# A change to a kernel

A Trainium2 kernel in raw Bass. Each change is traced through the code before it is run; then its result is given, and at the end why.

## The inputs

From the reference program:

~~~python
D_MODEL = 1024
BATCH = 1
SEQ = 256
DEPTH = 2
GRID_W = 64
CTX_LEN = 256
Q_BLOCK = 128
EPS = 1e-6
ROPE_BASE = 10000.0
N_MOD = 6
SC_WIDTH = D_MODEL // 2
SC_IN = 3 * SC_WIDTH
SC_KERNEL = 3
MLA_V = 128
MLA_NOPE = 128
MLA_ROPE = 64
MLA_HEADS = (D_MODEL - SC_WIDTH) // MLA_V
MLA_Q_RANK = 3 * D_MODEL // 8
MLA_KV_RANK = D_MODEL // 4
EVEN_IN = SC_IN + MLA_Q_RANK + MLA_KV_RANK + MLA_ROPE
MLA_SCALE = (MLA_NOPE + MLA_ROPE) ** -0.5
DIFF_WIDTH = 3 * D_MODEL // 4
DIFF_HEAD = 64
DIFF_HEADS = DIFF_WIDTH // (2 * DIFF_HEAD)
DIFF_SCALE = DIFF_HEAD ** -0.5
FNET_WIDTH = D_MODEL - DIFF_WIDTH
FNET_GROUPS = 4
FNET_GROUP_DIM = FNET_WIDTH // FNET_GROUPS
ODD_IN = 3 * DIFF_WIDTH + FNET_WIDTH
D_FF = ((8 * D_MODEL // 3 + 127) // 128) * 128
N_EXPERTS = 8
TOP_K = 2
kernel_name = 'hybrid_diffusion_conv_mla_diffattn_fnet_moe'
_drawn_inputs = setup_inputs
def setup_inputs(seed: int = 0) -> dict:
    key = jax.random.key(seed)
    ks = iter(list(jax.random.split(key, 32)))
    ne, no = (DEPTH + 1) // 2, DEPTH // 2
    D, F, E = D_MODEL, D_FF, N_EXPERTS
    def nrm(shape, std):
        return std * jax.random.normal(next(ks), shape, jnp.float32)
    def gain(shape):
        return 1.0 + nrm(shape, 0.02)
    return {
        'x': nrm((BATCH, SEQ, D), 1.0),
        'c': nrm((BATCH, D), 1.0),
        'ctx': nrm((BATCH, CTX_LEN, D), 1.0),
        'c_ctx': nrm((D,), 1.0),
        'ev_mod_w': nrm((ne, D, N_MOD * D), 0.5 * D ** -0.5),
        'ev_mod_b': nrm((ne, N_MOD * D), 0.02),
        'ev_norm_g': gain((ne, 4, D)),
        'ev_w_in': nrm((ne, D, EVEN_IN), D ** -0.5),
        'ev_conv_w': nrm((ne, SC_KERNEL, SC_WIDTH), SC_KERNEL ** -0.5),
        'ev_q_norm_g': gain((ne, MLA_Q_RANK)),
        'ev_w_uq': nrm((ne, MLA_Q_RANK, MLA_HEADS * (MLA_NOPE + MLA_ROPE)), MLA_Q_RANK ** -0.5),
        'ev_kv_norm_g': gain((ne, MLA_KV_RANK)),
        'ev_w_ukv': nrm((ne, MLA_KV_RANK, MLA_HEADS * (MLA_NOPE + MLA_V)), MLA_KV_RANK ** -0.5),
        'ev_w_out': nrm((ne, D, D), D ** -0.5),
        'ev_ffn_gate': nrm((ne, D, F), D ** -0.5),
        'ev_ffn_up': nrm((ne, D, F), D ** -0.5),
        'ev_ffn_down': nrm((ne, F, D), F ** -0.5),
        'od_mod_w': nrm((no, D, N_MOD * D), 0.5 * D ** -0.5),
        'od_mod_b': nrm((no, N_MOD * D), 0.02),
        'od_norm_g': gain((no, 4, D)),
        'od_w_in': nrm((no, D, ODD_IN), D ** -0.5),
        'od_lambda': nrm((no, 4, DIFF_HEAD), 0.1),
        'od_subln_g': gain((no, 2 * DIFF_HEAD)),
        'od_w_out': nrm((no, D, D), D ** -0.5),
        'od_router': nrm((no, D, E), D ** -0.5),
        'od_exp_gate': nrm((no, E, D, F), D ** -0.5),
        'od_exp_up': nrm((no, E, D, F), D ** -0.5),
        'od_exp_down': nrm((no, E, F, D), F ** -0.5),
    }
def setup_inputs(seed=0):
    import zlib
    import numpy as np
    out = dict(_drawn_inputs(seed))
    spreads = {}
    factors = {'ev_q_norm_g': 4.879, 'ev_kv_norm_g': 7.227, 'od_subln_g': 4.159}
    for name, (base, spread) in spreads.items():
        noise = np.random.default_rng([zlib.crc32(name.encode()), seed]).standard_normal(out[name].shape)
        drawn = base * np.exp(spread * noise) if base else spread * noise
        out[name] = __import__('jax').numpy.asarray(drawn.astype(out[name].dtype))
    for name, factor in factors.items():
        out[name] = (out[name] * factor).astype(out[name].dtype)
    return out
~~~

## The kernel

This version passes the check below. Parts that the changes do not touch are left out, as marked.

~~~python
import math
from contextlib import ExitStack
import concourse.bass as bass
import numpy as np
from concourse import mybir
ALU = mybir.AluOpType
ACT = mybir.ActivationFunctionType
AX = mybir.AxisListType
F32 = mybir.dt.float32
F32R = mybir.dt.float32r
I32 = mybir.dt.int32
P = 128
D = 1024
KD = D // P
# ... lines 15 to 18 left out
NE = 8
# ... lines 20 to 40 left out
SLOTS = 11
SPLITS = 3
# ... lines 43 to 67 left out
for _n, _w in (("cond", 16), ("mod_b0", 96), ("mod_b1", 96), ("norm0", 64), ("norm1", 64), ("conv", 12),
               ("qn", QR), ("kvn", KVR), ("subln", 1), ("lam", 4), ("router", 64)):
# ... lines 70 to 142 left out
TURN = {q: (g + 1) % 11 for q, (kind, g, _) in enumerate(ORDER) if kind == "d" and g != 8}
# ... lines 144 to 149 left out
def build(nc, x_d, vec_d, cst_d, rope_d, dft_d, uq_d, ukv_d, w_d, out_d):
# ... lines 151 to 153 left out
    with ExitStack() as ctx:
# ... lines 155 to 161 left out
        ps = ctx.enter_context(nc.psum_tensor("ps", [P, 8, 512], F32))
# ... lines 163 to 170 left out
        cst = sb("cst", [P, 5, P])
        ident, ones, tri, iota, rot = (cst[:, i, :] for i in range(5))
# ... lines 173 to 248 left out
        router = vc("router").rearrange("p (k e) -> p k e", k=KD)
        lower = vc("mod_b0", 0, 64).rearrange("p (a b) -> p a b", a=NE)
        router_shift, shift_logits = vc("mod_b0", 64, 72), vc("mod_b0", 72, 80)
# ... lines 252 to 255 left out
        L, ex, picked, rank = eight(16), eight(32), eight(48), eight(64)
        top, neg_top, ex_sum, tok_rinv, gate_first, gate_last = (small[:, at:at + 2] for at in (10, 12, 14, 80, 82, 84))
# ... lines 258 to 265 left out
        def turned(t, a, b):
            bank, first = (2 * t, 0) if a < 4 else (2 * t + 1, 4) if a < 6 else (7 - 3 * t, 6)
            return ps[:, bank, (a - first) * P:(b - first) * P]
# ... lines 269 to 299 left out
        def _(sp):
            sp.dma_start(vec[:, :], vec_d).then_inc(vecs_loaded, 16)
            for p, (kind, i) in enumerate(RING):
                if p == 1:
                    sp.dma_start(cst[:, :, :], cst_d).then_inc(sem("cst_loaded"), 16)
# ... lines 305 to 364 left out
        def _(act):
            chain = [0]
            def link(ins):
                chain[0] += 1
                ins.then_inc(sem("act_chain"), 1)
# ... lines 370 to 441 left out
            for p in range(WIN):
# ... lines 443 to 446 left out
                bank = 2 * (p % 2)
# ... lines 448 to 450 left out
                act.activation(dst[0], ps[:, bank, :], ACT.Copy)
                act.activation(dst[1], ps[:, bank + 1, :], ACT.Copy).then_inc(evac_act, 1)
# ... lines 453 to 470 left out
            def attention(name, units, exp, out, begun=None):
                s_ = lambda k: sem(f"{name}_{k}")
                for i in range(len(units) + 3):
# ... lines 474 to 480 left out
                    if 2 <= i <= len(units) + 1:
# ... lines 482 to 486 left out
                        pt, bank = (pt_e, 2) if name == "mla" else (pt_o, 4)
                        act.activation(pt[:, u % 2, 0:n], ps[:, bank + u % 2, 0:n], ACT.Copy).then_inc(s_("pt"), 1)
# ... lines 489 to 498 left out
            def out_e(u):
                h, j, _, _ = units[u]
# ... lines 501 to 596 left out
            def project(p):
                act.wait_ge(w_used, M_OIN + p + 1)
                bank = evac_banks(("i", p))[0]
                if p == OIN_F:
                    act.activation(f_o[:, :, :], ps[:, bank:bank + 2, 0:TL], ACT.Copy).then_inc(evac_act, 1)
                elif p >= OIN_V:
                    c = (p - OIN_V) * 256
                    act.activation(v_o[:, :, c:c + 256],
                                   ps[:, bank:bank + 2, :].rearrange("p b (t n) -> p (b t) n", t=2),
                                   ACT.Copy).then_inc(evac_act, 1)
                elif p >= OIN_K:
                    j = 2 * (p - OIN_K)
                    act.activation(k_o[:, j:j + 2, :], ps[:, bank:bank + 2, :], ACT.Copy).then_inc(evac_act, 1)
                else:
                    act.activation(q_o[:, 2 * p:2 * p + 2, :], ps[:, bank:bank + 2, 0:TL], ACT.Copy, scale=-DIFF_SCALE).then_inc(evac_act, 1)
# ... lines 612 to 659 left out
            def exp_o(i):
                for m in range(2):
                    ins = act.activation(pr_o[:, i % 2, m, :], ps[:, 2 * ((i + 1) % 2) + m, :], ACT.Exp,
                                         bias=small[:, 16 + 2 * i + m:17 + 2 * i + m], scale=-1.0,
                                         accum_out=small[:, 40 + 2 * i + m:41 + 2 * i + m])
                return ins
            def out_o(u):
                h, j, _, _ = ounits[u]
# ... lines 668 to 697 left out
            for p in range(4):
# ... lines 699 to 703 left out
                bank = evac_banks(("t", p))[0]
                squares(N_OY, lambda k: ps[:, bank + k % 2, 0:TL], chunks=(2 * p, 2 * p + 1))
                for k in (2 * p, 2 * p + 1):
                    ins = act.activation(y_o[:, k, :], ps[:, bank + k % 2, 0:TL], ACT.Copy, scale=scl[:, 1, 1, k, 0:1])
                ins.then_inc(evac_act, 1)
# ... lines 709 to 716 left out
            act.activation(tok_rinv, tok_sum, ACT.Ln, bias=eps[:, 0:1], scale=1.0 / D).then_inc(sem("tok_ln"), 1)
            act.wait_ge(sem("tok_ln"), 1)
            act.activation(tok_rinv, tok_rinv, ACT.Exp, scale=-0.5).then_inc(sem("tok_root"), 1)
            act.wait_ge(sem("tok_root"), 1)
            for t, h in tok_parts:
                for a, b in ss_parts[h:2 * h + 1]:
                    ins = act.activation(plain_part(t, a, b), by_pairs(turned(t, a, b)), ACT.Copy, scale=tok_rinv[:, t:t + 1])
                ins.then_inc(sem("tok_f32"), 1)
            act.wait_ge(sem("top_ready"), 1)
            for t in range(2):
                act.activation(ex[:, t, :], L[:, t, :], ACT.Exp, bias=neg_top[:, t:t + 1]).then_inc(sem("ex_ready"), 1)
# ... lines 728 to 747 left out
            def experts(no):
                at = Pass(no)
                def split_next(e, j):
                    J = at.J + j
# ... lines 752 to 823 left out
        def _(dve):
            chain = [0]
            def link(ins):
                chain[0] += 1
                ins.then_inc(sem("dve_chain"), 1)
                dve.wait_ge(sem("dve_chain"), chain[0])
            done = [0]
            def split(upto):
                while done[0] <= min(upto, MAIN - 1):
                    s = done[0]
                    for h in range(2):
                        dve.wait_ge(w_hi, 2 * s + h + 1)
                        ins = dve.tensor_tensor(wl[:, s % SPLITS, half(h)], slot(ring_slot("main", s))[:, half(h)],
                                                wh[:, s % SPLITS, half(h)].bitcast(F32), ALU.subtract)
                    ins.then_inc(w_lo, 1)
# ... lines 839 to 842 left out
            def counted(n, k, ins):
                assert T_AT[n, k] == turned[0]
                turned[0] += 1
                ins.then_inc(t_ready, 1)
# ... lines 847 to 941 left out
            for p in range(WIN + 1):
# ... lines 943 to 955 left out
                bank = 2 * (p % 2)
                dve.tensor_copy(tmp[p % 2], ps[:, bank, :]).then_inc(sem("c_copied"), 1)
                dve.wait_ge(sem("c_copied"), p - 1)
                dve.tensor_tensor(cu[:, p - 2, :, 1:257], ps[:, bank + 1, :].rearrange("p (s t) -> p s t", s=2),
# ... lines 960 to 976 left out
            def rotate(dst, turned, w, signal, buf, heads):
                t = tmp[buf][0:w, 0:heads * TL].rearrange("p (h t) -> p h t", h=heads)
                for h in range(heads):
                    dve.tensor_tensor(t[:, h, :], turned[:, h, :], sinb[0:w, :], ALU.mult)
                    ins = dve.tensor_tensor(dst[:, h, :], dst[:, h, :], cosb[0:w, :], ALU.mult)
                link(ins)
# ... lines 983 to 990 left out
            def attention(name, units, scale, scaled, out, begun=None):
                s_ = lambda k: sem(f"{name}_{k}")
# ... lines 993 to 1022 left out
            def out_e(u):
                h, j, _, _ = units[u]
# ... lines 1025 to 1074 left out
            link(dve.tensor_tensor(weighed, router, mod1[:, 24:24 + KD, 0:1].broadcast_to([P, KD, NE]), ALU.mult))
# ... lines 1076 to 1103 left out
                    if k is not None:
                        if k >= 2:
                            dve.wait_ge(res_done, RES_BEFORE[n] + k - 1)
                        normed(n, y2_e[:, k, cols], tmp[k % 2][:, cols], k)
                    before = (k if k is not None else chunks[-1] + 1) - 1
                    if before in chunks:
                        residual_add(n, 0, 3, before, tmp[before % 2][:, cols])
            inverse(N_EFL)
            sub_residual(N_EFL, range(KD))
            inverse(N_EFC)
            sub_residual(N_EFC, range(2))
            modulate(N_O1L)
            sub_residual(N_EFC, range(2, 4))
            split(M_OIN + 2)
            sub_residual(N_EFC, range(4, KD))
            dve.wait_ge(res_done, 4 * KD)
            dve.memset(small[:, 9:10], 0.0).then_inc(sem("y2_used"), 1)
            split(M_OIN + 3)
            def beside(k):
                if k == 4:
                    split(M_OIN + 4)
            modulate(N_O1C, beside)
            dve.wait_ge(sem("mod_cols"), N_MOD // JOINT)
            take_modulation(1, GAP_MODS - MOD_LAYER0, N_MOD - MOD_LAYER0)
            link(scale_pre(1, 2, 32))
            link(dve.tensor_tensor(router, router, scl[:, 1, 2, :, 0:1].broadcast_to([P, KD, NE]), ALU.mult))
            scale_post(1, 3, 40).then_inc(sem("last_scales"), 1)
            for p in range(OIN_F, OIN):
                split(M_OIN + p + 2)
                if p == 5:
                    dve.wait_ge(sem("shift_logits"), 1)
                    dve.tensor_copy(shift_logits, ps[:, 6, 0:NE]).then_inc(sem("shift_taken"), 1)
                t = p - OIN_F
                if t < 6:
                    dve.wait_ge(sem("orope_ps"), t + 1)
                    dst = q_o[:, 2 * t:2 * t + 2, :] if t < 3 else k_o[:, 2 * t - 6:2 * t - 4, 0:TL]
                    rotate(dst, ps[:, 4 + (t + 1) % 2, :].rearrange("p (h t) -> p h t", h=2), P, sem("orope_done"), t % 2, 2)
            def four_low():
                dve.wait_ge(sem("four_hi"), 1)
                dve.tensor_tensor(al[:, 6:8, 0:TL], ps[:, 6, :].rearrange("p (a b) -> p a b", a=2),
                                  ah[:, 6:8, 0:TL].bitcast(F32), ALU.subtract).then_inc(sem("four_lo"), 1)
            ounits = diff_units()
            def scaled_o(i):
                at = 40 + 2 * i
                first, second = (pr_o[:, i % 2, m, :] for m in range(2))
                link(dve.tensor_scalar(second, second, small[:, at + 1:at + 2], small[:, 7:8], ALU.mult, ALU.mult))
                return dve.scalar_tensor_tensor(out=first, in0=first, scalar=small[:, at:at + 1], in1=second, op0=ALU.mult, op1=ALU.add)
            attention("diff", ounits, 1.0, scaled_o, lambda u: None, four_low)
            for h in range(DH + 1):
                if h % 2 == 0 and h < DH:
                    dve.wait_ge(sem("oroot"), h // 2 + 1)
                if h < DH:
                    dve.scalar_tensor_tensor(out=o_o[:, h, :], in0=o_o[:, h, :], scalar=small[:, 8:9],
                                             in1=o_rinv[:, h, :], op0=ALU.mult, op1=ALU.mult).then_inc(sem("o_ready"), 1)
                if h:
                    dve.wait_ge(sem("o_hi"), h)
                    dve.tensor_tensor(al[:, h - 1, 0:TL], o_o[:, h - 1, :], ah[:, h - 1, 0:TL].bitcast(F32), ALU.subtract
                                      ).then_inc(sem("o_lo"), 1)
            split(M_OOUT + 3)
            def first_split(j):
                for h in range(2):
                    dve.wait_ge(w_hi, 2 * (MAIN + j) + h + 1)
                    ins = dve.tensor_tensor(wl[:, j, half(h)], slot(j)[:, half(h)], wh[:, j, half(h)].bitcast(F32), ALU.subtract)
                ins.then_inc(w_lo, 1)
            first_split(0)
            first_split(1)
            dve.wait_ge(evac_act, evacs(("t", 3), "act"))
            inverse(N_OY)
            pair = lambda v: v.rearrange("p (a b) -> p a b", a=2)
            for p in range(KD // 2):
                if p >= 2:
                    dve.wait_ge(res_done, RES_BEFORE[N_OY] + p - 1)
                two = slice(2 * p, 2 * p + 2)
                counted(N_OY, p, dve.tensor_tensor(pair(tmp[p % 2]), y_o[:, two, :], rinv[:, None, 0:TL].broadcast_to([P, 2, TL]), ALU.mult))
                dve.wait_ge(t_ready, T_AT[N_OY, p] + 1)
                dve.tensor_tensor(x[:, two, 0:TL], x[:, two, 0:TL], pair(tmp[p % 2]), ALU.add).then_inc(res_done, 1)
            dve.wait_ge(sem("tok_squared"), 2 * len(ss_parts))
            dve.tensor_reduce(tok_sum, tok_ss, AX.X, ALU.add).then_inc(sem("tok_summed"), 1)
            dve.wait_ge(sem("logits_ps"), 1)
            dve.wait_ge(sem("tok_root"), 1)
            for t in range(2):
                ins = dve.scalar_tensor_tensor(out=L[:, t, :], in0=ps[:, 5 + t, 0:NE], scalar=tok_rinv[:, t:t + 1], in1=shift_logits,
                                               op0=ALU.mult, op1=ALU.add)
            link(ins)
            link(dve.tensor_reduce(top, L, AX.X, ALU.max))
            dve.tensor_scalar(neg_top, top, -1.0, None, ALU.mult).then_inc(sem("top_ready"), 1)
            pairs = [P, 2, NE, NE]
            other, own = L[:, :, None, :].broadcast_to(pairs), L[:, :, :, None].broadcast_to(pairs)
            ahead, equal = (t2[:, at:at + 128].rearrange("p (t a b) -> p t a b", t=2, a=NE) for at in (0, 128))
            dve.tensor_tensor(ahead, other, own, ALU.is_gt)
            link(dve.tensor_tensor(equal, other, own, ALU.is_equal))
            link(dve.tensor_tensor(equal, equal, lower[:, None, :, :].broadcast_to(pairs), ALU.mult))
            link(dve.tensor_tensor(ahead, ahead, equal, ALU.add))
            link(dve.tensor_reduce(rank, ahead, AX.X, ALU.add))
            dve.tensor_scalar(picked, rank, 1.5, None, ALU.is_lt).then_inc(sem("mask_ready"), 1)
            dve.wait_ge(sem("rank_ps"), 1)
            link(dve.scalar_tensor_tensor(out=flat(rank), in0=ps[:, 6, 16:32], scalar=1.0, in1=flat(picked), op0=ALU.add, op1=ALU.mult))
            for t in range(2):
                ins = dve.tensor_scalar(sel[:, t, :], iota, rank[:, t, 0:1], -1.0, ALU.subtract, ALU.is_equal)
            ins.then_inc(sem("sel_ready"), 1)
            dve.wait_ge(sem("rank_ps"), 2)
            dve.tensor_reduce(cnt[:, :], ps[:, 5, 32:40], AX.X, ALU.max).then_inc(sem("count_ready"), 1)
            tok_rows = lambda t: tok[:, t, :].rearrange("p (a n) -> p a n", a=4)
            def scaled_tokens():
                dve.wait_ge(sem("rows_spread"), 16 * 2)
                for t in range(2):
                    dve.wait_ge(sem("tok_f32"), 3 + t)
                    dve.tensor_tensor(tok_rows(t), plain_tok[t], scale_rows, ALU.mult).then_inc(sem("tok_scaled"), 1)
            def shifted_tokens():
                for t in range(2):
                    dve.wait_ge(sem("tok_scaled"), t + 1)
                    dve.tensor_tensor(tok_rows(t), tok_rows(t), shift_rows, ALU.add).then_inc(sem("tok_shifted"), 1)
            def places():
                dve.wait_ge(sem("ex_ready"), 2)
                by_expert = [P, 2, NE]
                link(dve.tensor_tensor(ex, ex, picked, ALU.mult))
                link(dve.tensor_reduce(ex_sum, ex, AX.X, ALU.add))
                link(dve.reciprocal(ex_sum, ex_sum))
                link(dve.tensor_tensor(ex, ex, ex_sum[:, :, None].broadcast_to(by_expert), ALU.mult))
                link(dve.scalar_tensor_tensor(out=L, in0=iota[:, None, 0:NE].broadcast_to(by_expert), scalar=float(SLOTS_OF), in1=picked,
                                              op0=ALU.mult, op1=ALU.mult))
                link(dve.tensor_tensor(L, L, rank, ALU.add))
                dve.tensor_reduce(row_max, L, AX.X, ALU.max)
                link(dve.tensor_reduce(row_sum, L, AX.X, ALU.add))
                dve.tensor_scalar(rows_of[:, 2:4], row_max, -1.0, None, ALU.add)
                dve.scalar_tensor_tensor(out=rows_of[:, 0:2], in0=row_sum, scalar=-1.0, in1=row_max, op0=ALU.add, op1=ALU.subtract
                                         ).then_inc(sem("rows_ready"), 1)
                for t in range(2):
                    ins = dve.tensor_scalar(back_sel[:, t, :], iota, rank[:, t, NE - 1:NE], -1.0, ALU.subtract, ALU.is_equal)
                link(ins)
                for t in range(2):
                    ins = dve.tensor_scalar(back_sel[:, t, :], back_sel[:, t, :], ex[:, t, NE - 1:NE], None, ALU.mult)
                ins.then_inc(sem("back_sel"), 1)
                link(dve.tensor_tensor(L, L, row_max[:, :, None].broadcast_to(by_expert), ALU.is_equal))
                link(dve.tensor_tensor(L, L, ex, ALU.mult))
                link(dve.tensor_reduce(gate_last, L, AX.X, ALU.add))
                link(dve.tensor_tensor(ex, ex, L, ALU.subtract))
                dve.memset(half_ss, 0.0).then_inc(sem("y_ready"), 1)
                dve.tensor_reduce(gate_first, ex, AX.X, ALU.add).then_inc(sem("gates_ready"), 1)
            dve.wait_ge(sem("count_ready"), 1)
            most = dve.value_load(cnt[0:1, 0:1], min_val=0, max_val=TL)
            summed_rows = [0]
            def sum_rows(count):
                dve.wait_ge(sem("gates_ready"), 1)
                dve.wait_ge(sem("rows_back"), 16 * 4 * count)
                for t in range(2):
                    dve.tensor_scalar(first_row[:, t, :], first_row[:, t, :], gate_first[:, t:t + 1], None, ALU.mult
                                      ).then_inc(sem("rows_summed"), 1)
                for t in range(2):
                    dve.wait_ge(sem("rows_summed"), summed_rows[0] + t + 1)
                    dve.scalar_tensor_tensor(out=last_row[:, t, :], in0=last_row[:, t, :], scalar=gate_last[:, t:t + 1],
                                             in1=first_row[:, t, :], op0=ALU.mult, op1=ALU.add).then_inc(sem("rows_summed"), 1)
                summed_rows[0] += 4
            def first_gathered():
                for h in range(2):
                    dve.wait_ge(sem("first_xe_h"), h + 1)
                    remainder(xe_first, h).then_inc(sem("first_xe_l"), 1)
            def remainder(v, h):
                part = slice(4 * h, 4 * h + 4)
                return dve.tensor_tensor(flat(xel[:, part, :]), v[h], flat(xeh[:, part, :]).bitcast(F32), ALU.subtract)
            def gathered(count):
                dve.wait_ge(sem("xe_h"), count)
                dve.tensor_tensor(flat(xel[:, :, :]), ps[:, 6:8, :].rearrange("p a b -> p (a b)"), flat(xeh[:, :, :]).bitcast(F32),
                                  ALU.subtract).then_inc(sem("xe_l"), 1)
            def experts(no):
                at = Pass(no)
                def split_next(e, j):
                    J = at.J + j
                    for h in range(2):
                        dve.wait_ge(w_hi, 2 * PER_EXPERT * e + (2 * (MAIN + J) + h + 1))
                        ins = dve.tensor_tensor(wl[:, J % SPLITS, piece_half(h)], slot(J % SLOTS)[:, piece_half(h)],
                                                wh[:, J % SPLITS, piece_half(h)].bitcast(F32), ALU.subtract)
                    ins.then_inc(w_lo, 1)
# ... lines 1277 to 1352 left out
        def _(pool):
# ... lines 1354 to 1359 left out
            for n in range(2 * NE):
                pool.dma_start(sent[n * P:(n + 1) * P, :], zeros).then_inc(sem("rows_cleared"), 16)
                pool.dma_start(back[n * P:(n + 1) * P, :], zeros).then_inc(sem("rows_cleared"), 16)
            pool.wait_ge(sem("last_scales"), 1)
            pool.wait_ge(w_used, M_OIN + OIN)
            for n, columns in enumerate((scl[:, 1, 2, :, 0], mod1[:, 24:24 + KD, 0])):
                pool.dma_start(flat_rows[n].rearrange("(k p) -> p k", p=P), columns, allow_slow_non_contiguous=True).then_inc(sem("rows_flat"), 16)
            pool.wait_ge(sem("rows_flat"), 16 * 2)
            for n, dst in enumerate((scale_rows, shift_rows)):
                pool.dma_start(dst, flat_rows[n:n + 1, :].rearrange("o (a n) -> o a n", a=4).broadcast_to([P, 4, TL])).then_inc(sem("rows_spread"), 16)
            pool.wait_ge(sem("rows_spread"), 16 * 2)
            rows = lambda c: bass.IndirectOffsetOnAxis(ap=rows_of[:, c:c + 1], axis=0)
            pool.wait_ge(sem("rows_ready"), 1)
            pool.wait_ge(sem("tok_shifted"), 2)
            pool.wait_ge(sem("rows_cleared"), 16 * 4 * NE)
            for c in range(SENT):
                pool.indirect_dma_start(sent[:, :], rows(c), tok[:, c % 2, :], None).then_inc(sem("rows_moved"), 16)
            pool.wait_ge(sem("rows_moved"), 16 * SENT)
            pool.wait_ge(sem("first_ps"), 2)
            def keep(e, at):
                pool.wait_ge(sem("y_ready"), e + (at.done + 2))
                pool.dma_start(back[bass.ds(SLOTS_OF * e + P * at.no, P), :].rearrange("s (a f) -> s a f", a=4), y
                               ).then_inc(sem("rows_moved"), 16)
            def experts(no):
                at = Pass(no)
                def fetch(e, after):
                    if after is not None:
                        pool.wait_ge(sem("xe_ps"), after)
                    pool.dma_start(came, sent[bass.ds(SLOTS_OF * e + P * no, P), :].rearrange("s (a f) -> s a f", a=4)
                                   ).then_inc(sem("came"), 16)
                if no:
                    fetch(0, at.done - 1)
                fetch(1, at.done if no else None)
                with pool.Fori(0, NE - 2) as e:
                    keep(e, at)
                    fetch(e + 2, e + (at.done + 1))
                keep(NE - 2, at)
            def fetch_rows():
                for c in range(4):
                    pool.indirect_dma_start((first_row, last_row)[c // 2][:, c % 2, :], None, back[:, :], rows(c)
                                            ).then_inc(sem("rows_back"), 16)
            pool.wait_ge(sem("count_ready"), 1)
            most = pool.value_load(cnt[0:1, 0:1], min_val=0, max_val=TL)
            experts(0)
            pool.wait_ge(sem("rows_moved"), 16 * (SENT + NE - 1))
            pool.wait_ge(w_lo, MAIN + PIECES - SLOTS + 2)
            fetch_rows()
            with pool.If(most > P):
                pool.wait_ge(sem("y_rest"), 1)
                keep(NE - 1, Pass(0))
                pool.wait_ge(sem("rows_moved"), 16 * (SENT + NE))
                experts(1)
                pool.wait_ge(sem("y_rest"), 2)
                keep(NE - 1, Pass(1))
                pool.wait_ge(sem("rows_moved"), 16 * (SENT + 2 * NE))
                pool.wait_ge(sem("rows_back"), 16 * 4)
                fetch_rows()
        @block.tensor
        def _(pe):
            def mm3(out, lh, ll, rh, rl, start, stop):
                pe.matmul(out, lh, rh, start=start, stop=False)
                pe.matmul(out, lh, rl, start=False, stop=False)
                return pe.matmul(out, ll, rh, start=False, stop=stop)
            summed = [0]
            def sum_square(n, k, parts=1, first=None, last=None):
                j = SQ_AT[n, k]
                assert j == summed[0]
                summed[0] += 1
                count = {N_Q: QR, N_KV: KVR, N_EYL: 4, N_EYC: 4}.get(n, KD)
                cols = cols_of(n)
                W = cols.stop - cols.start
                if k == 0 and sums_free(n):
                    pe.wait_ge(root_ready, sums_free(n))
                pe.wait_ge(sq_ready, j + 1)
                for i in range(parts):
                    mm = pe.matmul(ps[:, bank_of(n), 0:W], ones, sq[:, j % 2, i * W:(i + 1) * W], start=(k == 0 and i == 0),
                                   stop=(k == count - 1 and i == parts - 1))
                mm.then_inc(ssq_done, 1)
# ... lines 1438 to 1443 stand in the diff
                    if p:
                        sum_squares(n, (2 * p - 2, 2 * p - 1))
                sum_squares(n, (6, 7))
            def mod_piece(n):
                q, j = divmod(n, JOINT)
                pe.wait_ge(*ring_landed("mod", n))
                if j == 0 and q >= 2:
                    pe.wait_ge(sem("mod_rows"), q - 1)
                w = slot(ring_slot("mod", n))
                for k in range(KD):
                    at = 32 * (k % 4)
                    mm = pe.matmul(ps[at:at + 32, 6 + q % 2, 0:256], cond_columns(k, j), w[:, k * 256:(k + 1) * 256],
                                   start=(j == 0 and k < 4), stop=(j == JOINT - 1 and k >= 4))
                mm.then_inc(mod_used, 1)
            def mod_cols(q):
                pe.wait_ge(sem("mod_rows"), q + 1)
                at = 256 + 48 * (JOINT * q // MOD_LAYER0) + 4 * JOINT * (q % (MOD_LAYER0 // JOINT) // 2)
                out = ps[:, 6 + q % 2, at:at + 4 * JOINT].rearrange("p (j c s) -> p j c s", c=2, s=2)
                for c in range(2):
                    mm = pe.matmul(out[:, :, c, :], mod_row(q)[:, c * P:(c + 1) * P], pick_rows, start=True, stop=True)
                mm.then_inc(sem("mod_cols"), 1)
            def claim(e):
                older = [max([v for v in EVACS[:EVAC_AT[e]] if b in evac_banks(v)], key=EVAC_AT.get, default=None)
                         for b in evac_banks(e)]
                for who, taken in (("act", evac_act), ("dve", evac_dve)):
                    counts = [evacs(v, who) for v in older if v and evac_by(v) == who]
                    if counts:
                        pe.wait_ge(taken, max(counts))
            def half_piece(s, bank, h, ready=None, between={}):
                b = s % SPLITS
                cols = slice(h * TL, (h + 1) * TL)
                order = [(c, k) for k in range(KD) for c in range(2)] if ready else [(c, k) for c in range(2) for k in range(KD)]
                for n, (c, k) in enumerate(order):
                    if ready and c == 0:
                        ready(k)
                    at = k * 256 + c * P
                    opens, closes = (n == 0, n == 2 * KD - 1) if ready else (k == 0, k == KD - 1)
                    mm = mm3(ps[:, bank, c * TL:(c + 1) * TL], wh[:, b, at:at + P], wl[:, b, at:at + P],
                             ah[:, k, cols], al[:, k, cols], opens, closes)
                    if (c, k) in between:
                        between[c, k]()
                    if n == 2 * KD - 1:
                        mm.then_inc(w_used if h else sem("half_used"), 1)
            def piece(s, W, first=None, widths=(P, P), tokens=False, half_way=None):
                pe.wait_ge(w_lo, s + 1)
                claim(main_evac(s))
                bank = evac_banks(main_evac(s))[0]
                b = s % SPLITS
                if tokens:
                    for t in range(4):
                        if t == 2 and half_way:
                            half_way()
                        for k in range(KD):
                            mm = mm3(ps[:, bank + t // 2, (t % 2) * 256:(t % 2) * 256 + 256],
                                     ah[:, k, t * P:(t + 1) * P], al[:, k, t * P:(t + 1) * P],
                                     wh[:, b, k * 256:(k + 1) * 256], wl[:, b, k * 256:(k + 1) * 256],
                                     k == 0, k == KD - 1)
                else:
                    order = [(c, k) for k in range(KD) for c in range(2)] if first else [(c, k) for c in range(2) for k in range(KD)]
                    for c, k in order:
                        if first and c == 0:
                            first(k)
                        at = k * 256 + c * P
                        mm = mm3(ps[:, bank + c, 0:W], wh[:, b, at:at + P], wl[:, b, at:at + P],
                                 ah[:, k, 0:W], al[:, k, 0:W], k == 0, k == KD - 1)
                mm.then_inc(w_used, 1)
            pe.wait_ge(cond_ready, 1)
            mod_piece(0)
            mod_piece(1)
            pe.wait_ge(sem("cst_loaded"), 16)
            pe.wait_ge(sem("lam_prod"), 1)
            pe.matmul(ps[:, 5, 0:2], ones[0:64, :], small[0:64, 0:2], start=True, stop=True).then_inc(sem("lam_sums"), 1)
            pe.wait_ge(sem("pick_ready"), 1)
            def filler(n):
                mod_piece(n)
                if n % JOINT == 1 and n > JOINT:
                    mod_cols(n // JOINT - 1)
            filler(2)
            for n in range(3, MOD_FIRST):
# ... lines 1523 to 1563 left out
            def attention(name, units, scores, pv, pr, filler, begun=0, ahead=0, paired=False):
                s_ = lambda k: sem(f"{name}_{k}")
# ... lines 1566 to 1677 left out
            sum_squares(N_EFC, range(2, KD))
            sum_squares(N_O1L)
            mod_piece(GAP_MODS + 1)
            mod_piece(GAP_MODS + 2)
            pe.wait_ge(sem("y2_dve"), 4)
            def turn(t):
                src = q_o[:, 2 * t:2 * t + 2, :] if t < 3 else k_o[:, 2 * t - 6:2 * t - 4, 0:TL]
                pe.wait_ge(evac_act, evacs(("i", t if t < 3 else t - 3 + OIN_K), "act"))
                if t >= 2:
                    pe.wait_ge(sem("orope_done"), t - 1)
                else:
                    pe.wait_ge(root_ready, ROOT_AT[N_O1C] + 1)
                pe.matmul(ps[:, 4 + (t + 1) % 2, :], rot, src, start=True, stop=True).then_inc(sem("orope_ps"), 1)
            def latent_chunk(k):
                pe.wait_ge(mod_lo, MOD_BEFORE[N_O1L] + k + 1)
                if k in (2, 5):
                    filler(GAP_MODS + 2 + (k + 1) // 3)
            def context_sum(k):
                if 2 <= k < 6:
                    sum_square(N_O1C, k + 2)
            def context_chunk(k):
                pe.wait_ge(mod_lo, MOD_BEFORE[N_O1C] + k + 1)
            ounits = diff_units()
            def scores_o(i):
                h, j, n, _ = ounits[i]
                for m in range(2):
                    mm = pe.matmul(ps[:, 2 * ((i + 1) % 2) + m, :], q_o[64 * m:64 * m + 64, h, j * P:(j + 1) * P],
                                   k_o[64 * m:64 * m + 64, h, :], start=True, stop=True)
                return mm
            def first_scores():
                pe.wait_ge(evac_act, evacs(("i", 8), "act"))
                pe.wait_ge(sem("orope_done"), 4)
                scores_o(0).then_inc(sem("diff_scores"), 1)
            for p in range(OIN):
                piece(M_OIN + p, T if OIN_K <= p < OIN_V else TL, {0: latent_chunk, 2: context_sum, OIN_K: context_chunk}.get(p), tokens=p >= OIN_V,
                      half_way=first_scores if p == OIN - 1 else None)
                if p == 1:
                    sum_squares(N_O1C, range(4))
                if p < 3:
                    filler(GAP_MODS + 5 + p)
                if p == 3:
                    mod_cols(11)
                if OIN_F <= p < OIN_F + 6:
                    turn(p - OIN_F)
                if p == 4:
                    pe.wait_ge(sem("router_shift"), 1)
                    pe.wait_ge(sem("last_scales"), 1)
                    pe.matmul(ps[:, 6, 0:NE], ones, router_shift, start=True, stop=True).then_inc(sem("shift_logits"), 1)
                if p == 7:
                    pe.wait_ge(sem("dftc_loaded"), 16)
                    pe.wait_ge(sem("dftt_loaded"), 16)
                    pe.wait_ge(evac_act, evacs(("i", OIN_F), "act"))
                    pe.wait_ge(sem("shift_taken"), 1)
                    for t in range(2):
                        for c in range(2):
                            mm = pe.matmul(ps[:, 6 + t, c * 256:(c + 1) * 256], f_o[:, c, t * P:(t + 1) * P], dftc, start=True, stop=True)
                    mm.then_inc(sem("four_ps"), 1)
            pe.wait_ge(sem("four_mid"), 1)
            for c in range(2):
                for n in range(4):
                    t, part = n // 2, n % 2
                    mm = pe.matmul(ps[:, 6, c * TL:(c + 1) * TL], mid[:, 2 * t + c, part * P:(part + 1) * P],
                                   dftt[:, 2 * t + part, :], start=(n == 0), stop=(n == 3))
            mm.then_inc(sem("four_ps"), 1)
            pe.wait_ge(evac_act, evacs(("i", OIN - 1), "act"))
            pe.wait_ge(sem("orope_done"), 6)
            def head_sums(n):
                pe.wait_ge(sem("osq_ready"), n + 1)
                pe.matmul(ps[:, HEAD_SUMS[n], :], ones, o_sq[:, 2 * n:2 * n + 2, :], start=True, stop=True).then_inc(sem("ossq_done"), 1)
            def early_norms(i):
                if i == 2:
                    pe.wait_ge(sem("four_lo"), 1)
                if i == len(ounits) + 1:
                    pe.wait_ge(sem("diff_exp"), len(ounits))
                    for n in range(DH // 2 - 1):
                        head_sums(n)
            attention("diff", ounits, scores_o, lambda u, b: v_o[:, b, ounits[u][0] * P:(ounits[u][0] + 1) * P],
                      lambda u, b: pr_o[:, u % 2, 0, b * P:(b + 1) * P], early_norms, 1, 1)
            pe.wait_ge(sem("diff_out"), len(ounits))
# ... lines 1757 to 1762 stand in the diff
                for t in range(2):
                    mm = pe.transpose(turned(t, k, k + 1), x[:, k, t * P:(t + 1) * P], ident)
                if k + 1 in [b for _, b in ss_parts]:
                    mm.then_inc(sem("tok_ps"), 1)
# ... lines 1767 to 1772 stand in the diff
            pe.matmul(ps[:, 6, 24:32], ones, both[:, 0:8], start=False, stop=True).then_inc(sem("rank_ps"), 1)
            pe.matmul(ps[:, 5, 32:40], ones, both[:, 0:8], start=True, stop=False)
            pe.matmul(ps[:, 5, 32:40], ones, both[:, 8:16], start=False, stop=True).then_inc(sem("rank_ps"), 1)
            def first_gather():
                pe.wait_ge(sem("sel_ready"), 1)
                for h in range(2):
                    for k in range(4 * h, 4 * h + 4):
                        for t in range(2):
                            if k == 4 * h:
                                pe.wait_ge(sem("tok_f32"), 2 * h + t + 1)
                            mm = pe.matmul(ps[:, 6 + h, (k % 4) * P:(k % 4 + 1) * P], plain_tok[t][:, k // 2, (k % 2) * P:(k % 2 + 1) * P], sel[:, t, :],
                                           start=(t == 0), stop=(t == 1))
                    mm.then_inc(sem("first_ps"), 1)
            def gather(count):
                pe.wait_ge(sem("came"), 16 * count)
                for k in range(KD):
                    mm = pe.transpose(ps[:, 6 + k // 4, (k % 4) * P:(k % 4 + 1) * P], came[:, k // 2, (k % 2) * P:(k % 2 + 1) * P], ident)
                mm.then_inc(sem("xe_ps"), 1)
            first_gather()
            pe.wait_ge(sem("count_ready"), 1)
            most = pe.value_load(cnt[0:1, 0:1], min_val=0, max_val=TL)
            def experts(no):
                at = Pass(no)
                def gate_up(J, g, half, e):
                    b = J % SPLITS
                    pe.wait_ge(w_lo, PER_EXPERT * e + (MAIN + J + 1))
                    for k in range(4):
                        kk = 4 * half + k
                        mm = mm3(ps[:, g % 2, :], xeh[:, kk, :], xel[:, kk, :], wh[:, b, k * 512:(k + 1) * 512],
                                 wl[:, b, k * 512:(k + 1) * 512], kk == 0, kk == KD - 1)
                    mm.then_inc(w_used, 1)
                def down(J, g, e, halves=False):
                    b = J % SPLITS
                    pe.wait_ge(w_lo, PER_EXPERT * e + (MAIN + J + 1))
                    pe.wait_ge(sem("hT_lo"), 11 * e + (at.turned + g + 1))
                    order = [(f, c) for c in range(2) for f in range(2)] if halves else [(f, c) for f in range(2) for c in range(2)]
                    for f, c in order:
                        w0 = f * D + c * 512
                        mm = mm3(ps[:, 3 + c, :], sh[:, g % 2, f * P:(f + 1) * P], sl[:, g % 2, f * P:(f + 1) * P],
                                 wh[:, b, w0:w0 + 512], wl[:, b, w0:w0 + 512], g == 0 and f == 0, g == 10 and f == 1)
                        if halves and (f, c) == (1, 0):
                            mm.then_inc(sem("y_half"), 1)
                    mm.then_inc(w_used, 1)
                def turn_hidden(g, count):
                    pe.wait_ge(sem("moe_hid"), count)
                    for b in range(2):
                        mm = pe.transpose(ps[:, 5, b * P:(b + 1) * P], hh(g)[:, b * P:(b + 1) * P], ident)
                    mm.then_inc(sem("hid_T"), 1)
                def body(e, order, turn):
                    for q, (kind, g, half) in enumerate(order):
                        J = at.J + 2 + q
                        if (kind, g, half) == ("gu", 0, 0):
                            pe.wait_ge(sem("xe_h"), e + (at.done + 1))
                            pe.wait_ge(sem("xe_l"), e + (at.done + 1))
                        if (kind, g) == ("d", 0):
                            pe.wait_ge(sem("y_ready"), e + (at.done + 1))
                        if kind == "gu":
                            gate_up(J, g, half, e)
                        else:
                            down(J, g, e, order is LAST_ORDER and g == 10)
                        if q == GATHER and order is ORDER:
                            gather(e + (at.done + 1))
                        if q in turn:
                            g = turn[q]
                            if q >= GATHER - 1:
                                pe.wait_ge(sem("hT_lo"), 11 * e + (at.turned + (g or 11)))
                            turn_hidden(g, 11 * e + (at.hid + (g or 11) + 1))
                if no:
                    pe.wait_ge(sem("out_ready"), 16 * no)
                    gather(at.done)
                    pe.wait_ge(sem("xe_h"), at.done)
                    pe.wait_ge(sem("xe_l"), at.done)
                for half in range(2):
                    if not no:
                        pe.wait_ge(sem("first_xe_h"), half + 1)
                        pe.wait_ge(sem("first_xe_l"), half + 1)
                    gate_up(at.J + half, 0, half, 0)
                turn_hidden(0, at.hid + 1)
# ... lines 1851 to 1893 left out
def _constants():
    cst = np.zeros((P, 5, P), np.float32)
    r = np.arange(P)
    cst[r, 0, r] = 1.0
    cst[:, 1, :] = 1.0
    cst[:, 2, :] = r[:, None] < r[None, :]
    cst[:, 3, :] = r[None, :]
    for m in range(P):
        if m % 64 < 32:
            cst[m + 32, 4, m] = -1.0
        else:
            cst[m - 32, 4, m] = 1.0
# ... lines 1906 to 1919 left out
    both = np.stack([np.cos(a), -np.sin(a)]) / norm
    dft[:, 256:] = both.reshape(2, 2, P, TL).transpose(2, 1, 0, 3).reshape(P, 1024)
    return cst, rope, dft
def kernel(x, c, ctx, c_ctx, ev_mod_w, ev_mod_b, ev_norm_g, ev_w_in, ev_conv_w, ev_q_norm_g, ev_w_uq,
# ... lines 1924 to 1939 left out
    cst, rope, dft = _constants()
# ... lines 1941 to 1959 left out
        both = np.stack([gate[e].reshape(D, NF, P), up[e].reshape(D, NF, P)], 2)
        both = both.reshape(2, 4, P, 11, 512).transpose(3, 0, 2, 1, 4).reshape(11, 2, P, PIECE)
# ... lines 1962 to 1972 left out
    arrays = {"x": xT, "vec": vec, "cst": cst, "rope": rope, "dft": dft, "uq": _chunked(A(ev_w_uq)[0]),
# ... lines 1974 to 1981 left out
~~~

## The check

Each version is built for the chip and then run in the instruction-level simulator with its race detector on. The run must end, and the outputs must be finite and agree with the reference within bounds. A version can fail by a data race, a semaphore race, a deadlock, NaN or inf, wrong values, a read of memory that it has not written, or a refusal by the build. The simulator fills memory that was never written with NaN and refuses most reads of bytes that still belong to an earlier tile. The race detector takes semaphore waits and drains, with what follows from them, as order. Queue order serves between TensorE's matmuls and transposes, except in the row-tile case below; on another engine it does not order a compute instruction's write after an earlier compute instruction's read, whatever the distance. It also counts as data races, when nothing orders them, two engines on one PSUM bank and 32-partition quadrant, reads included; two matmuls from different row tiles of one tiling mode into one bank and quadrant; and two Pool instructions in which different Q7 cores both read or both write the same 16 partitions, the cores being counted from each operand's start partition. A wait on an engine's compute instruction covers its earlier compute instructions. Most reads of SBUF or PSUM bytes last written under another tensor's name are refused, padding included.

## Change 1, to the kernel above

~~~diff
--- before.py
+++ after.py
@@ -1438,6 +1438,9 @@
             def sum_squares(n, chunks=range(KD)):
                 for k in chunks:
                     sum_square(n, k)
+            def keep_busy(bank, times):
+                for _ in range(times):
+                    pe.matmul(ps[:, bank, :], ones, cst[:, 0:4, :].rearrange("p a b -> p (a b)"), start=True, stop=True)
             def out_pieces(first, W, n, ready=None):
                 for p in range(4):
                     piece(first + p, W, None if p else ready)
@@ -1757,6 +1760,7 @@
             head_sums(DH // 2 - 1)
             out_pieces(M_OOUT, TL, N_OY, lambda k: pe.wait_ge(sem("o_lo"), min(k + 1, DH)))
             pe.wait_ge(evac_act, evacs(("t", 3), "act"))
+            keep_busy(6, 2)
             for k in range(KD):
                 if k % 2 == 0:
                     pe.wait_ge(res_done, RES_BEFORE[N_OY] + k // 2 + 1)
@@ -1767,6 +1771,7 @@
                 for t in range(2):
                     mm = pe.matmul(ps[:, 5 + t, 0:NE], x[:, k, t * P:(t + 1) * P], router[:, k, :], start=(k == 0), stop=(k == KD - 1))
             mm.then_inc(sem("logits_ps"), 1)
+            keep_busy(6, 4)
             pe.wait_ge(sem("mask_ready"), 1)
             both = small[:, 48:64]
             pe.matmul(ps[:, 6, 16:32], tri, both, start=True, stop=False)
~~~

### Trace

1. The diff, hunk by hunk.
 - Hunk 1 defines `keep_busy(bank, times)`: matmuls into all of `ps[:, bank, :]`, stationary `ones`, moving `cst[:, 0:4, :]` (4×128 = 512 columns), start and stop both set, no increment, no wait.
 - Hunk 2 calls `keep_busy(6, 2)` after the wait on `evacs(("t", 3), "act")`, before the chunk loop of token transposes.
 - Hunk 3 calls `keep_busy(6, 4)` after `mm.then_inc(sem("logits_ps"), 1)` and before `pe.wait_ge(sem("mask_ready"), 1)`.

2. Operands of the new matmul. `ones` is `cst[:, 1, :]`, [128, 128] fp32. The moving view is [128, 512] and the output is 512 fp32, which is 2048 bytes and exactly one bank. The Trainium skill's PSUM page allows one matmul output up to one bank. `cst` was filled by a DMA and the tensor queue waits `cst_loaded` >= 16 early on. Planes 0 to 3 are ident, ones, tri and iota, all written and finite. Nothing here is refused on the printed lines.

3. Hunk 2: does anything still use bank 6 when the two matmuls run? Printed earlier users include these. `shift_logits` is copied out by VectorE and `shift_taken` is waited before the `four_ps` matmuls. The second Fourier product in bank 6 is read by `four_low`, and `early_norms` waits `four_lo` at i == 2. The output pieces use banks 0 to 3, not bank 6; they are evacuated by ScalarE, and the wait on `("t", 3)` precedes the call. `HEAD_SUMS` and `bank_of(N_OY)` are in left-out lines, so whether ScalarE's root still reads a sum in bank 6 cannot be told here.

4. Hunk 2, later users. `turned(t, a, b)` uses for t = 0 banks 0, 1 and 7, and for t = 1 banks 2, 3 and 4. Bank 6 is not among them. The logits matmul for t = 1 begins with `start=(k == 0)` and overwrites columns 0 to 7 of bank 6, so the filler's values there do not survive. On the printed lines this place closes on the `start` flag.

5. Hunk 3: what is live in bank 6? The loop `pe.matmul(ps[:, 5 + t, 0:NE], ...)` puts t = 0 logits in bank 5 and t = 1 logits in bank 6, columns 0 to 7. At k = 0 they open, at k = 7 they close, and the last one (t = 1) increments `logits_ps` to 1.

6. Who reads them? VectorE does, after `dve.wait_ge(sem("logits_ps"), 1)` and `dve.wait_ge(sem("tok_root"), 1)`: for t = 1, `in0=ps[:, 5 + t, 0:NE]` is `ps[:, 6, 0:8]` on all 128 partitions.

7. Is the filler held until that read is done? Tensor order is: last logits matmul, four filler matmuls to bank 6, then `mask_ready`. The signal behind VectorE's read that TensorE waits for is `mask_ready`, raised at `picked` after the `link` chain; it is waited after the fillers. Between `logits_ps` and the fillers stands no wait at all. So a write of `ps[:, 6, 0:512]` and a read of `ps[:, 6, 0:8]` have no order in either direction, on the same bank and all four quadrants. Previously the first write to bank 6 after the logits was `ps[:, 6, 16:32]`, behind `mask_ready`.

8. Would values also go wrong? The filler sums column values over 128 partitions: columns 0 to 7 lie in the ident plane, so each product is 1. If the filler lands first, the t = 1 logits all read 1. VectorE may also still be waiting on `tok_root`, so that outcome is likely, and routing of tokens 128 to 255 would be spoilt. The PSUM page says the chip does not arbitrate two engines on one bank and quadrant but raises `PSUM_COLLISION`.

9. Later uses of bank 6: `ps[:, 6, 16:32]` opens with `start=True` after `mask_ready`, on the same queue as the fillers, so those rank sums overwrite the filler data. No further fault there.

10. Weighing. Step 7's unordered pair exists on every schedule, since no printed wait connects the fillers and VectorE's read of the second token tile's logits. The race detector counts it both as overlapping bytes and as a shared bank and quadrant. Wrong routing is the consequence behind it. The forecast is a data race on PSUM bank 6.

Verdict before the run: it fails with a data race (chance of passing: 2 in 100).

### Result

The version failed with a data race.

~~~text
PsumBankConflict: PSUM bank conflict (core 0): DVE READ(ps) and the earlier PE WRITE(ps) both use PSUM bank 6, partitions 0-31, and nothing orders them: the earlier instruction is PE instruction #4198 and engine DVE is only synchronized with PE instructions through #4194.
Prior Instruction I-10685 :  PE Matmult out=[dt.float32@ps_set+3072:[[4096, 128], [1, 512]]] in=[dt.float32@cst_set:[[640, 128], [1, 512]], dt.float32@cst_set+128:[[640, 128], [1, 128]]] start_tensor_calc=True stop_tensor_calc=True tile_size=(128, 128) tile_position=(0, 0) 
Current Instruction I-4522 : DVE TensorScalarPtr out=[dt.float32@small_set+24:[[96, 128], [1, 8]]] in=[dt.float32@ps_set+3072:[[4096, 128], [1, 8]], dt.float32@small_set+81:[[96, 128], [1, 1]], dt.float32@vec_set+88:[[422, 128], [1, 8]]] op0=AluOpType.mult reverse0=False op1=AluOpType.add reverse1=False apply_transpose=False is_tensor_scalar_addr=False is_scalar_tensor_tensor=True is_tensor_tensor_scan=False negate_second_output=False  update:S[dve_chain]++1
~~~

## Trying a fix

Step 7 found it: DVE's read at `ps_set+3072` is the t = 1 `in0=ps[:, 5 + t, 0:NE]`. PE #4198 is the last `keep_busy(6, 4)` matmul; DVE's `logits_ps` wait reaches only #4194. Here the fillers are made to wait for that read; with the logits laid out as they are, no other bank is free.

~~~diff
--- before.py
+++ after.py
@@ -1772,4 +1772,5 @@
                     mm = pe.matmul(ps[:, 5 + t, 0:NE], x[:, k, t * P:(t + 1) * P], router[:, k, :], start=(k == 0), stop=(k == KD - 1))
             mm.then_inc(sem("logits_ps"), 1)
+            pe.wait_ge(sem("top_ready"), 1)
             keep_busy(6, 4)
             pe.wait_ge(sem("mask_ready"), 1)
~~~

`top_ready` is raised by `neg_top`, which VectorE issues after the linked reads of both logits banks, so the fillers come after them. It needs only earlier tensor work, so no deadlock arises, and the rank sums still reopen bank 6 behind the fillers. The first run passed `keep_busy(6, 2)` without a complaint, though its neighbours stand partly in left-out lines. The remaining risk is small. Chance of passing: 94 in 100.

The patched version passed the check.

The patched version passed: with the wait on `top_ready`, bank 6 is no longer in conflict. It was not run on a chip. The patch cures the fault, but gives up the filler's overlap with VectorE's logits read, the linked maximum and `neg_top`; the four matmuls remain between `top_ready` and `mask_ready`. A semaphore raised right after the read would release them earlier. No run tested `keep_busy(6, 2)` alone.

## Why change 1 failed

The deciding rule is the check's and the PSUM page's: two engines on one bank and quadrant need an order. Before the change, the next bank-6 write after the logits, `ps[:, 6, 16:32]`, stood behind `mask_ready`, which follows VectorE's read. A chip could be harmed too: the page gives `PSUM_COLLISION` for overlap, and a filler landing first replaces the logits (not run).

The trace in hindsight. The forecast was right, and step 7 decided it. Step 3 left the users behind `HEAD_SUMS` and `bank_of(N_OY)` open, since those lines are left out; the patched version keeps `keep_busy(6, 2)` and passes, so the check finds no conflict there. Step 8's consequence, second-tile logits all 1, is sound if the filler lands first, but its "likely" rests on a guess about `tok_root` timing; the message names the filler as the earlier instruction, which agrees with it, but prints no values.

To carry over. When filler matmuls are added to keep TensorE busy, check that every other engine's access, read or write, to the target bank in the quadrants that the filler writes is ordered before or after the filler, and that values still needed there are read before it. An order before the next useful write alone is not enough.
